# A change to a kernel

A Trainium2 kernel in raw Bass. Each change is traced through the code before it is run; then its result is given, and at the end why.

## The inputs

From the reference program:

~~~python
D_MODEL = 2048
BATCH = 1
SEQ = 256
DEPTH = 2
PLE_DIM = 256
N_EVEN = (DEPTH + 1) // 2
N_ODD = DEPTH // 2
CHUNK = 64
CONV_W = 4
EPS = 1e-6
A_DK = 128
A_WIDTH = D_MODEL // 2
A_HEADS = A_WIDTH // A_DK
A_DV = A_WIDTH // A_HEADS
A_QK = A_HEADS * A_DK
B_WIDTH = D_MODEL // 2
B_BLOCK = 128
B_BLOCKS = B_WIDTH // B_BLOCK
LRU_C = 8.0
C_DK = 128
C_DV = 256
C_WIDTH = D_MODEL
C_HEADS = C_WIDTH // C_DV
C_QK = C_HEADS * C_DK
EVEN_IN = 2 * A_QK + 2 * A_WIDTH + 2 * B_WIDTH
EVEN_MIX = A_WIDTH + B_WIDTH
ODD_IN = 2 * C_QK + 3 * C_WIDTH + 2 * C_HEADS
ODD_MIX = C_WIDTH
N_EVEN_2 = (DEPTH + 1) // 2
N_ODD_2 = DEPTH // 2
N_MEM = 256
ROPE_THETA = 500000.0
ROT_FRAC = 4
Q_BLOCK = 128
MLA_HEADS = 8
MLA_Q_RANK = 512
MLA_KV_RANK = 256
MLA_NOPE = 128
MLA_ROPE = 64
MLA_V = 128
MOBA_HEADS = 8
MOBA_DH = 128
MOBA_BLOCK = 256
MOBA_TOPK = 3
MOBA_QCHUNK = 32
SWA_HEADS = 16
SWA_KV_HEADS = 2
SWA_DH = 64
SWA_WINDOW = 128
DIL_HEADS = 6
DIL_DH = 128
MEM_HEADS = 4
MEM_DH = 128
def setup_inputs(seed=0):
    out = dict(first_inputs(seed))
    for name, value in second_inputs(seed + 1).items():
        if name != "x":
            out[name + "_2"] = value
    return out
def setup_inputs(seed=0):
    import zlib
    import numpy as np
    out = dict(_drawn_inputs(seed))
    spreads = {}
    factors = {'e_norm': 4.604,
     'a_lb_logits': 8.0,
     'a_norm': 7.356,
     'b_conv_b': 3.951,
     'b_b_r': 8.0,
     'b_b_i': 8.0,
     'o_norm': 5.548,
     'c_conv_b': 8.0,
     'c_b_i': 8.0,
     'c_norm': 8.0,
     'ple_norm': 4.487,
     'ev_norm_g_2': 8.0,
     'ev_q_norm_g_2': 8.0,
     'ev_kv_norm_g_2': 8.0,
     'ev_mem_norm_g_2': 8.0,
     'od_norm_g_2': 8.0,
     'od_sinks_2': 48.776,
     'od_mem_norm_g_2': 8.0,
     'final_norm_g_2': 7.852}
    for name, (base, spread) in spreads.items():
        noise = np.random.default_rng([zlib.crc32(name.encode()), seed]).standard_normal(out[name].shape)
        drawn = base * np.exp(spread * noise) if base else spread * noise
        out[name] = __import__('jax').numpy.asarray(drawn.astype(out[name].dtype))
    for name, factor in factors.items():
        out[name] = (out[name] * factor).astype(out[name].dtype)
    return out
~~~

## The kernel

This version passes the check below. Parts that the changes do not touch are left out, as marked.

~~~python
import numpy as np
T = 256
P = 128
D = 2048
KD = D // P
EPS = 1e-6
SLOTS = 4
RAW_SLOTS = 8
CELLS_MAX = 4
PACKED = P // 2
NEG = -1.0e30
def stage_table():
# ... lines 13 to 52 left out
def unit_cells(blocks, nb):
    n = 2 if blocks < 16 else 8 if blocks == 16 else 10
    small, more = divmod(blocks, n)
    out, k = [], 0
    for q in range(n):
        m = small + (q < more)
# ... lines 59 to 131 left out
def build(nc, A, out):
# ... lines 133 to 138 left out
    ADD, SUB, MUL, MAX = ALU.add, ALU.subtract, ALU.mult, ALU.max
# ... lines 140 to 142 left out
    with ctx:
# ... lines 144 to 165 left out
        rs = sb("rs", [P, 5, T])
        RS_LAYER, RS_PLE, RS_Q, RS_MEM, RS_FIRST = range(5)
# ... lines 168 to 172 left out
        small = sb("small", [P, 64])
# ... lines 174 to 181 left out
        ps = ctx.enter_context(nc.psum_tensor("ps", [P, 8, 512], F32))
# ... lines 183 to 211 left out
        sq_ready, sq_added, sums_ready = sem("sq_ready"), sem("sq_added"), sem("sums_ready")
        sq_folded = sem("sq_folded")
        var_ready, std_ready = sem("var_ready"), sem("std_ready")
# ... lines 215 to 254 left out
        for name, squares, additions in (("x", 8, 7), ("ple0", 8, 7), ("h1", 8, 7), ("mem", 8, 7), ("ple1", 8, 7),
                                         ("first", 16, 14), ("cq", 2, 1), ("ckv", 1, 0), ("x3", 8, 7), ("last", 8, 6)):
# ... lines 257 to 275 left out
        ROOTS = {"x": 0, "ple0": 1, "h1": 2, "mem": 3, "ple1": 4, "first": 5, "x2": 6, "cq": 7, "ckv": 8, "x3": 9,
                 "last": 10}
# ... lines 278 to 331 left out
        def wait_lo(eng, st, p, q, back=0):
# ... lines 333 to 338 left out
            last = st.pairs - 1
# ... lines 340 to 342 left out
            count = LO_COUNT[st.unit0 + last * st.upp + q]
            eng.wait_ge(lo_dve if mine else lo_pool, (p + before) * each + (count - last * each))
# ... lines 345 to 438 left out
        def _(pe):
# ... lines 440 to 508 left out
            def sums(name):
                acc, half = square_sums(name)
                if ROOTS[name] and not half:
                    pe.wait_ge(var_ready, ROOTS[name])
                pe.wait_ge(sq_folded, ROOTS[name] + 1)
                mm(ps[:, 7, half * T:half * T + T], ones[:, :], acc[:, 0, :], start=True, stop=True).then_inc(sums_ready, 1)
# ... lines 515 to 522 left out
            def turn_scale(n, *which):
                pe.wait_ge(rs_ready, n)
                for i, scale in enumerate(which):
                    for t in range(2):
                        at = T + 2 * i + t
                        ins = mm(ps[:, 7, at:at + 1], rs[:, scale, t * P:(t + 1) * P], ident[:, 0:1],
# ... lines 529 to 544 left out
            turn_scale(1, RS_LAYER)
# ... lines 546 to 620 left out
            turn_scale(2, RS_LAYER)
# ... lines 622 to 679 left out
            turn_scale(3, RS_LAYER, RS_MEM)
# ... lines 681 to 725 left out
            def attend(couples, gate, a, values_ready, memory_ready=None):
                def chunk(c):
                    p, first, last = gate_chunk(couples, c)
                    product(ST[gate], p, p % 2, units=range(first, last - int(c == len(couples) - 1)))
                scores(couples[0], memory_ready)
                chunk(0)
                for c, heads in enumerate(couples):
# ... lines 733 to 735 left out
                    else:
                        p, _, last = gate_chunk(couples, c)
                        product(ST[gate], p, p % 2, units=range(last - 1, last))
# ... lines 739 to 758 left out
            turn_scale(5, RS_LAYER)
# ... lines 760 to 767 left out
            pe.wait_ge(var_ready, ROOTS["last"])
            pe.wait_ge(sq_added, NORMS["last"][3])
            for b in range(2):
                mm(ps[:, 7, 0:T], ones[:, :], sq_sum[:, b, :], start=(b == 0), stop=False)
            for b in range(2):
                pe.wait_ge(sq_ready, NORMS["last"][2] + b)
                ins = mm(ps[:, 7, 0:T], ones[:, :], sq_own[:, b, :], start=False, stop=(b == 1))
            ins.then_inc(sums_ready, 1)
        @block.scalar
        def _(act):
# ... lines 778 to 809 left out
            def square(name, j, src, gain=None):
# ... lines 811 to 815 left out
                elif name == "last" and static and j == 7:
                    dst = sq_own
                elif static and j == 0:
                    dst = square_sums(name)[0]
                    if name != "x2":
                        act.wait_ge(var_ready, ROOTS[name])
# ... lines 822 to 830 left out
                else:
                    for b in range(2):
                        ins = af(dst[:, b, :], src[:, b, :], ACT.Square, scale=gain[:, b:b + 1])
# ... lines 834 to 836 left out
            def round_h(name, update, j, par, gain):
# ... lines 838 to 847 left out
                else:
                    for b in range(2):
                        ins = af(x[:, ds(j * 2 + b, 1), 0:T], hp[:, b:b + 1, :], ACT.Copy,
                                 scale=cols[:, ds(j * 2 + (COL_AT[gain] + b), 1)])
# ... lines 852 to 854 left out
            def gain_stream(name, j, par, src, gain):
                if not (isinstance(j, int) and j < 2):
                    act.wait_ge(x_ready, j + (XR[name] - 1))
                for b in range(2):
                    ins = af(spare(5 - par)[:, b, :], src[:, b, :], ACT.Copy,
                             scale=cols[:, ds(j * 2 + (COL_AT[gain] + b), 1)])
# ... lines 861 to 863 left out
            def root(name, which):
                act.wait_ge(var_ready, ROOTS[name] + 1)
                af(rs[:, which, :], ps[:, 6, 0:T], ACT.Abs_reciprocal_sqrt).then_inc(std_ready, 1)
# ... lines 867 to 881 left out
            af(small[:, 57:58], ones[:, 0:1], ACT.Copy)
# ... lines 883 to 886 left out
            def lru_sigmoids(n):
# ... lines 888 to 891 left out
                af(ob[:, 8 + n, :], pre[:, 0:T], ACT.Sigmoid, bias=col("b_b_r", 1, n)).then_inc(lr_act, 1)
                af(pre[:, T:2 * T], pre[:, T:2 * T], ACT.Sigmoid, bias=col("b_b_i", 1, n)).then_inc(lr_act, 1)
            def ein_behind(p, par, q):
                if (p, q) == (2, 2):
                    root("x", RS_LAYER)
                if (p, q) == (3, 1):
                    act.wait_ge(par_in, 1)
                    af(small[:, 0:24], small[:, 0:24], ACT.Exp).then_inc(par_exp, 1)
# ... lines 900 to 902 left out
                if p == 9:
# ... lines 904 to 908 left out
                    af(ps[:, 4 + q // 2, q % 2 * T:(q % 2 + 1) * T], r, ACT.Tanh,
                       scale=small[:, 40 + q:41 + q]).then_inc(lr_th, 1)
                    act.wait_ge(lr_th, q + 1)
                    af(r, r, ACT.Exp, scale=small[:, 48 + q:49 + q]).then_inc(lr_a, 1)
# ... lines 913 to 930 left out
            def hgrn_inputs(p, par, q):
                if p == 0 and 1 <= q <= 4:
# ... lines 933 to 935 left out
                    af(spare(4 + c), w[:, 8 + 2 * c:10 + 2 * c, :], ACT.Sigmoid, scale=-1.0).then_inc(hg_sig, 1)
# ... lines 937 to 941 left out
                if 0 <= hd < 8:
                    act.wait_ge(hg_sig, 9 + hd // 2)
                    af(w[:, 8 + hd, :], spare(4 + hd // 2)[:, hd % 2, :], ACT.Ln, bias=small[:, 24 + hd:25 + hd],
                       scale=small[:, 32 + hd:33 + hd]).then_inc(hg_logf, 1)
# ... lines 946 to 955 left out
            def head_roots(c):
                r = w[:, 8 + 2 * c:10 + 2 * c, :]
                act.wait_ge(hn_sums, c + 1)
                step(af(r, spare(HN_BANK[c]), ACT.Abs_reciprocal_sqrt, bias=small[:, 56:57], scale=1.0 / P))
# ... lines 960 to 1043 left out
            def tail(l, norm, gain):
# ... lines 1045 to 1057 left out
                def gate_norm(p, par, q):
                    if isinstance(p, int) and p == 0:
                        if q == 3:
                            round_h(None, so.name, 7, 1, None)
                        if q == 5:
                            root(ple.name, RS_PLE)
# ... lines 1064 to 1092 left out
            def oqk_behind(p, par, q):
                if isinstance(p, int):
                    end_of_gate(p, q, ST["gate0"], "h1", "o_norm")
                    if p == 1 and q == 4:
                        root("h1", RS_LAYER)
# ... lines 1098 to 1104 left out
            def mg_behind(p, par, q):
                if p == 0 and q == 4:
                    conv_sigmoid(7, 1)
                if p == 0 and q == 10:
                    act.wait_ge(mg_in, 1)
                    af(w[:, 36, :], w[:, 36, :], ACT.Exp, scale=-1.0).then_inc(mg_exp, 1)
# ... lines 1111 to 1122 left out
                if p == 1 and q == 13:
                    act.wait_ge(mg_g, 2)
                    af(small[:, 0:16], ps[:, 7, 0:16], ACT.Copy).then_inc(mg_gcols, 1)
# ... lines 1126 to 1128 left out
            stage("ogz", count=4, peel=4, behind=lambda p, par, q: root("mem", RS_MEM) if (p, q) == (2, 6) else None)
# ... lines 1130 to 1143 left out
            for hd in range(8):
                gates_chunk(3 * hd)
                act.wait_ge(ml_mask, hd + 1)
                for kt in range(2):
                    af(sm[:, 0, kt, kt * P:T], sm[:, 0, kt, kt * P:T], ACT.Exp, scale=-1.0,
                       bias=small[:, 8 * kt + hd:8 * kt + hd + 1]).then_inc(ml_e, 1)
                act.wait_ge(ml_s, hd + 1)
                af(ps[:, 5, T:2 * T], ps[:, 5, T:2 * T], ACT.Exp, scale=-2.0).then_inc(ml_e, 1)
# ... lines 1152 to 1157 left out
                af(w[:, 41, :], ps[:, 7, 0:T], ACT.Square, scale=float(np.sqrt(EPS))).then_inc(ml_e, 1)
# ... lines 1159 to 1163 left out
                af(w[:, 41, :], ps[:, 5, 0:T], ACT.Abs_reciprocal_sqrt).then_inc(ml_std, 1)
# ... lines 1165 to 1178 left out
            def evc_behind(p, par, q):
                end_of_gate(p, q, ST["gate1"], "first", "ev_norm")
                if (p, q) == (1, 4):
                    root("first", RS_FIRST)
                if (p, q) == (1, 6):
                    root("x2", RS_LAYER)
                if (p, q) in MEMORY_AT:
                    memory_stream(MEMORY_AT.index((p, q)))
            def rank_gain(name, j, bank, after):
                act.wait_ge(x_ready, after)
                act.wait_ge(pair_out, STORED["evc"] + j + 1)
                for b in range(2):
                    gain = col("ev_q_norm", 1, 2 * j + b) if name == "cq" else col("ev_kv_norm", 1, b)
                    ins = af(spare(bank)[:, b, :], w[:, 29 + 2 * j + b, :], ACT.Copy, scale=gain)
# ... lines 1193 to 1204 left out
            def rank_roots(p, par, q):
                if q == 4:
                    square("ckv", 0, w[:, 33:35, :])
                if q == 11:
                    root("cq", RS_Q)
                if q == 14:
                    root("ckv", RS_KV)
# ... lines 1212 to 1218 left out
            def exps(heads, a, which=(0, 1)):
                for i in which:
                    hd = heads[i]
                    act.wait_ge(at_neg, a + i + 1)
                    s4 = small[:, 16 * i:16 * i + 16]
                    for qt in range(2):
                        probs = ps[:, 4 + i, qt * T:qt * T + keys(hd, qt)]
                        ins = af(probs, probs, ACT.Exp, bias=s4[:, qt:qt + 1],
# ... lines 1227 to 1229 left out
                    if hd["sink"] is not None:
                        ins = af(s4[:, 4:6], s4[:, 0:2], ACT.Exp, bias=col("sinks", 1, hd["sink"]))
# ... lines 1232 to 1241 left out
            def attend(couples, gate, a, then):
                st = ST[gate]
                def chunk(c, start, end):
                    p, first, last = gate_chunk(couples, c)
                    for q in range(first, last)[start:end]:
                        rounded(st, p, q)
                def sigmoid(p):
                    act.wait_ge(pair_out, st.pair0 + p + 1)
                    af(gs[:, (st.pair0 + p) % 2, :, :], ps[:, banks(st, p), 0:T], ACT.Sigmoid).then_inc(g_sig, 1)
                chunk(0, 0, 4)
                exps(couples[0], a, (0,))
                chunk(0, 4, 5)
                exps(couples[0], a, (1,))
                chunk(0, 5, 8)
                for c, heads in enumerate(couples):
                    p, _, last = gate_chunk(couples, c)
                    for start, end in ((0, 2), (2, 4)):
                        if c + 1 < len(couples):
                            chunk(c + 1, start, end)
                        else:
                            for q in range(start, end):
                                rounded(ST[then], 0, q)
                        if start == 0:
                            turned_copy(heads, a + 2 * c)
                    if last == st.upp and heads[0]["sink"] is None:
                        sigmoid(p)
                    if c + 1 < len(couples):
                        for i in range(2):
                            chunk(c + 1, 4 + i, 5 + i)
                            exps(couples[c + 1], a + 2 * c + 2, (i,))
                        if last == st.upp and heads[0]["sink"] is not None:
                            sigmoid(p)
                        chunk(c + 1, 6, 8)
            attend(MLA_COUPLES, "evgate_a", 0, "evmoba")
            stage("evmoba", done=4)
            stage("evmobav", peel=2)
            stage("evmemq", peel=2)
            attend(MOBA_COUPLES, "evgate_b", 8, "evout")
            def evout_behind(p, par, q):
                if q == 5 and not (isinstance(p, int) and p == 0):
                    round_h("x3", "evout", p - 1, par + 1, "od_norm")
                if start_of(p, q, 8):
                    act.wait_ge(at_done, 20)
                    act.dma_start(rope[:], A["rope_od"]).then_inc(rope_loaded, 32)
                    for j in range(2):
                        stream("mem3", j, j)
            def memory3(j, par):
                if isinstance(j, int) and j < 2:
                    act.wait_ge(stream_loaded[par], 16 * ((STREAM["mem3"] + j) // 2 + 1))
                else:
                    act.wait_ge(stream_loaded[par], (j - par) * 8 + 16 * ((STREAM["mem3"] + par) // 2 + 1))
                gain_stream("mem3", j, par, sm[:, par, :, :], "od_mem_norm")
            def x3_norm(p, par, q):
                if isinstance(p, int) and p == 0 and q == 5:
                    round_h("x3", "evout", 7, 1, "od_norm")
                if isinstance(p, int) and p == 1 and q == 3:
                    root("x3", RS_LAYER)
                if q == 7:
                    if isinstance(p, int) and p == 1:
                        act.wait_ge(sq_added, NORMS["x3"][3])
                    memory3(p, par)
                    act.wait_ge(gained, p + (GAIN["mem3"] + 1))
                    stream("mem3", p + 2, par)
            def last_norm(p, par, q):
                if q == 5 and not (isinstance(p, int) and p == 0):
                    square_last(p - 1)
                    gain_last(p - 1)
            def square_last(j):
                act.wait_ge(pair_out, j + (ST["odout"].pair0 + 1))
                square("last", j, h[:, ds(j * 2, 2), :])
            def gain_last(j):
                act.wait_ge(sq_ready, j + (NORMS["last"][0] + 1))
                for b in range(2):
                    ins = af(h[:, ds(j * 2 + b, 1), :], h[:, ds(j * 2 + b, 1), :], ACT.Copy,
                             scale=cols[:, ds(j * 2 + (COL_AT["final_norm_2"] + b), 1)])
                    if b == 0:
                        step.post(ins)
                ins.then_inc(h_gained, 1)
            stage("evout", done=4, behind=evout_behind, peel=3)
            stage("odin", count=6, peel=2, behind=x3_norm)
            stage("odin", first=6, count=8, peel=2, behind=lambda p, par, q: memory3(p, par) if q == 7 else None)
            stage("odin", first=8, peel=2)
            stage("odkey")
            stage("odv")
            stage("odw")
            stage("odmemq", peel=2)
            stage("odmem", peel=2)
# ... lines 1329 to 1338 stand in the diff
                if b == 0:
                    step.post(ins)
            ins.then_inc(h_gained, 1)
        @block.vector
        def _(dve):
            step = Steps(dve, dve_step)
            tt, ts, stt, cp = (nc.vector.tensor_tensor, nc.vector.tensor_scalar, nc.vector.scalar_tensor_tensor,
                               nc.vector.tensor_copy)
            def split(src, gain, x, kt, count):
                if gain is not None:
                    step(tt(tb[:, :, :], src, wide(gain, 2), MUL))
                    src = tb[:, :, :]
                hi = x[:, ds(kt, 2), 0:T]
                step(cp(hi, src))
                tt(x[:, ds(kt, 2), T:2 * T], src, hi.bitcast(F32), SUB).then_inc(x_ready, 1)
                dve.wait_ge(x_ready, count)
            def lower(st, p, par):
                if isinstance(p, int) and p < st.lo_from:
                    return
                assert isinstance(p, int) or loop_first[0] >= st.lo_from or not st.lo_dve
                for q in st.lo_dve:
                    at, slot, n, unit, _ = unit_of(st, p, par, q)
                    dve.wait_ge(act_rounded, unit + 1)
                    tt(w_lo[:, slot, 0:n], raw[:, at, 0:n], w_hi[:, slot, 0:n].bitcast(F32), SUB).then_inc(lo_dve, 1)
            def halves_of(st, p, par):
                if st.name == "ein" and isinstance(p, int) and p == 0:
                    dve.wait_ge(unit_used, FRONT.index((0, st.upp - 1)) + 1)
                else:
                    dve.wait_ge(unit_used, p * st.upp + (st.unit0 + st.upp))
                return ps[:, banks(st, par), 0:T], ps[:, banks(st, par), T:2 * T]
            def sums_of(st, p, par):
                a, b = halves_of(st, p, par)
                n = b.shape[1]
                step(ts(tb[:, 0:n, :], b, 1.0, None, MUL))
                step(tt(a, a, tb[:, 0:n, :], ADD))
                return a
            def take(st, p, par, dst, scale):
                tt(dst, sums_of(st, p, par), along(rs[:, scale, :], st.nb), MUL).then_inc(pair_out, 1)
            def store(name, buf, at, scale, first=0, count=None, adding=None, behind=0):
                st = ST[name]
                def pair(p, par):
                    dst = buf[:, ds(p * st.nb + at, st.nb), :]
                    lower(st, p, par)
                    take(st, p, par, dst, scale)
                    if adding:
                        add_squares(adding, p - behind)
                count = st.pairs if count is None else count
                peel = max(first, min(count, st.lo_from)) if st.lo_dve else first
                for p in range(first, peel):
                    pair(p, p % st.turn)
                pairs_loop(dve, count, pair, peel, steps=step, per=2, turn=st.turn)
                dve.wait_ge(pair_out, STORED[name] + count)
            def root(name, which, width):
                half = square_sums(name)[1]
                dve.wait_ge(sums_ready, ROOTS[name] + (2 if name in ("first", "cq") else 1))
                ts(ps[:, 6, 0:T], ps[:, 7, half * T:half * T + T], 1.0 / width, EPS, MUL, ADD).then_inc(var_ready, 1)
                dve.wait_ge(std_ready, ROOTS[name] + 1)
                newton(rs[:, which, :], ps[:, 6, 0:T], ps[:, 6, T:2 * T], name in ("x", "h1", "ckv", "x3"))
            def add_squares(name, j):
                at, added, _, _ = NORMS[name]
                n, second = (2, int(name == "x2")) if name in ("first", "x2") else (1, 0)
                acc = square_sums(name)[0]
                dve.wait_ge(sq_ready, j * n + (at + second + 1))
                tt(acc, acc, sq_second if second else sq_next, ADD).then_inc(sq_added, 1)
                dve.wait_ge(sq_added, j * n + (added + second + 1 - n))
            def fold_squares(name):
                acc = square_sums(name)[0]
                if name == "ckv":
                    dve.wait_ge(sq_ready, NORMS["ckv"][2])
                tt(acc[:, 0, :], acc[:, 0, :], acc[:, 1, :], ADD).then_inc(sq_folded, 1)
            def lower_x(src, x, kt, count, gain=None):
                hi, lo = (x[:, ds(kt, 2), half * T:(half + 1) * T] for half in range(2))
                if gain is None:
                    tt(lo, src, hi.bitcast(F32), SUB).then_inc(x_ready, 1)
                else:
                    for b in range(2):
                        one = (x[:, ds(kt + b, 1), half * T:(half + 1) * T] for half in range(2))
                        hi, lo = one
                        ins = stt(lo, src[:, b:b + 1, :], cols[:, ds(kt + (COL_AT[gain] + b), 1)], hi.bitcast(F32),
                                  MUL, SUB)
# ... lines 1419 to 1427 left out
            def newton(r, v, t, tell=False):
                step(tt(t, v, r, MUL))
                step(stt(t, t, -0.5, r, MUL, MUL))
                if tell:
                    told[0] += 1
                    stt(r, t, 1.5, r, ADD, MUL).then_inc(rs_ready, 1)
                    dve.wait_ge(rs_ready, told[0])
                else:
                    step(stt(r, t, 1.5, r, ADD, MUL))
# ... lines 1437 to 1441 left out
            def log1p(y, zs, p, bank=6):
# ... lines 1443 to 1450 left out
                for k in range(9, 0, -1):
                    step(stt(p, p, 1.0 / (2 * k + 1), zz, ADD, MUL))
                step(stt(p, p, 1.0, z, ADD, MUL))
# ... lines 1454 to 1465 left out
            root("x", RS_LAYER, D)
            dve.wait_ge(cols_loaded, 16)
            l0, l1, lam = col("a_lb0"), col("a_lb1"), col("b_lambda")
            oml = small[:, 32:40]
            r_, ig = ob[:, 8:16, :], ob[:, 16:24, :]
            y_lru = w[:, 32:40, :]
            def bounds_in():
                step(tt(small[:, 24:32], l0, l1, MAX))
                step(tt(small[:, 0:8], l0, small[:, 24:32], SUB))
                step(tt(small[:, 8:16], l1, small[:, 24:32], SUB))
                step(stt(small[:, 40:48], lam, -1.0, lam, MUL, MAX))
                ts(small[:, 16:24], small[:, 40:48], -1.0, None, MUL).then_inc(par_in, 1)
            def bounds_out():
                dve.wait_ge(par_exp, 1)
                step(tt(small[:, 8:16], small[:, 0:8], small[:, 8:16], ADD))
                step(nc.vector.reciprocal(small[:, 8:16], small[:, 8:16]))
                step(tt(small[:, 24:32], small[:, 0:8], small[:, 8:16], MUL))
                step(ts(small[:, 32:40], small[:, 24:32], -1.0, 1.0, MUL, ADD))
                log1p(small[:, 16:24], small[:, 0:8], small[:, 40:48], 5)
                step(ts(small[:, 0:8], lam, -1.0, 0.0, MUL, MAX))
                step(tt(small[:, 40:48], small[:, 40:48], small[:, 0:8], ADD))
                step(ts(small[:, 40:48], small[:, 40:48], 8.0, None, MUL))
                ts(small[:, 48:56], small[:, 40:48], -1.0, None, MUL).then_inc(par_done, 1)
                step(tt(col("ev_norm"), col("ev_norm"), col("final_norm"), MUL))
            def convolve_block(n):
# ... lines 1491 to 1495 left out
                for k in (2, 1):
                    s = 3 - k
                    step(stt(acc[:, s:T], xb_[:, 0:T - s], tap(k), acc[:, s:T], MUL, ADD))
                step.post(stt(xc[:, 3:T], xb_[:, 0:T - 3], tap(0), acc[:, 3:T], MUL, ADD))
# ... lines 1500 to 1504 left out
            def values(name, p, scale, *runs):
# ... lines 1506 to 1508 left out
                for t in range(2):
                    at = 0
                    for k, (block, n) in enumerate(runs):
                        ins = ts(w[:, block:block + n, t * P:(t + 1) * P],
                                 ps[:, 2 * par + t, at * P:(at + n) * P].rearrange("p (a b) -> p a b", b=P),
                                 rst[:, scale + t:scale + t + 1], None, MUL)
# ... lines 1515 to 1525 left out
            for p in range(12):
                at = 32 + 2 * p if p < 4 else 2 * p - 8
                if p:
                    take(ST["ein"], p, p % 2, w[:, at:at + 2, :], RS_LAYER)
                    dve.wait_ge(pair_out, STORED["ein"] + p + 1)
                if p == 1:
                    dve.wait_ge(pair_out, STORED["ein"] + 1)
                    step(tt(w[:, 32:34, :], w[:, 32:34, :], along(rs[:, RS_LAYER, :], 2), MUL))
# ... lines 1534 to 1553 left out
                if p == 9:
                    for c in range(4):
                        dve.wait_ge(lr_th, 2 * c + 2)
                        dve.wait_ge(lr_sq, c + 1)
                        stt(spare(4 + c), ob[:, 24 + 2 * c:26 + 2 * c, :], 1.0, spare(4 + c), ADD, MUL).then_inc(lr_fix, 1)
# ... lines 1559 to 1584 left out
            def differences(g, level):
# ... lines 1586 to 1598 left out
                else:
                    def last(c):
                        return bv[:, :, 64 * c + 63:64 * c + 64].to_broadcast([P, n, 64])
                    step.post(cp(ev[:, :, 128:192], bv[:, :, 128:192]))
                    step.post(tt(ev[:, :, 192:256], bv[:, :, 192:256], last(2), ADD))
                    step.post(tt(ev[:, :, 64:128], last(1), bv[:, :, 64:128], SUB))
                    step(tt(ev[:, :, 0:64], last(0), bv[:, :, 0:64], SUB))
                    ins = tt(ev[:, :, 0:64], ev[:, :, 0:64], last(1), ADD)
# ... lines 1607 to 1643 left out
            def results(slot):
                p = ZX_END.get(slot - 1)
                if p is not None:
                    buf, at = (w, 24) if p < 2 else (ob, 28) if p < 6 else (w, 16)
                    store("einz", buf, at, RS_LAYER, p, p + 1)
            def mixed(g, k):
                dve.wait_ge(hn_gate, 2 * g + k + 1)
                for j in range(2):
                    hd = 4 * g + 2 * k + j
                    ins = stt(w[:, hd, :], spare(6 + k)[:, j, :], col("a_norm", 1, hd), w[:, 24 + hd, :], MUL, MUL)
# ... lines 1654 to 1656 left out
            def head_out(c):
                v, r, yc = spare(HN_BANK[c]), w[:, 8 + 2 * c:10 + 2 * c, :], w[:, 2 * c:2 * c + 2, :]
                dve.wait_ge(hn_std, c + 1)
                step(stt(v, v, P * EPS, roots_squared(c), ADD, MUL))
                step(stt(v, v, -3.0 * P, r, ADD, MUL))
                dve.wait_ge(hn_mix, c + 1)
                stt(v, v, -0.5 / P, yc, MUL, MUL).then_inc(hn_y, 1)
# ... lines 1664 to 1671 left out
            step(nc.vector.memset(small[:, 56:57], EPS))
# ... lines 1673 to 1710 left out
            store("einz", w, 16, RS_LAYER, 7, 8)
# ... lines 1712 to 1731 left out
            def tail(l, x_h, x_next, gain_next, x_next_buf):
# ... lines 1733 to 1747 left out
                root(f"ple{l}", RS_PLE, D)
                sg = ST[f"gate{l}"]
                def gate_pair(p, par, pl=w, pl_at=16):
# ... lines 1751 to 1755 left out
                    for b in range(2):
                        step.post(stt(a[:, b:b + 1, :], a[:, b:b + 1, :],
# ... lines 1758 to 1760 left out
                    step(tt(a, a, along(rs[:, RS_PLE, :], 2), MUL))
# ... lines 1762 to 1779 left out
            root("h1", RS_LAYER, D)
            def convolve(p, par):
                for b in range(2):
# ... lines 1783 to 1786 left out
                    for k in (2, 1):
                        sh = 3 - k
                        step(stt(acc[:, :, sh:T], src[:, :, 0:T - sh], tap(k), acc[:, :, sh:T], MUL, ADD))
                    stt(acc[:, :, 3:T], src[:, :, 0:T - 3], tap(0), acc[:, :, 3:T], MUL, ADD).then_inc(cv_pre, 1)
# ... lines 1791 to 1795 left out
            def oqk_pair(p, par):
                take(ST["oqk"], p, par, w[:, ds(p * 2, 2), :], RS_LAYER)
# ... lines 1798 to 1814 left out
            tt(w[:, 32:33, :], a, along(rs[:, RS_LAYER, :], 1), MUL).then_inc(pair_out, 1)
# ... lines 1816 to 1820 left out
            stt(t1, gx, -1.0, gx, MUL, MAX).then_inc(mg_in, 1)
# ... lines 1822 to 1847 left out
            store("ogz", oa, 0, RS_LAYER, 0, 2)
            root("mem", RS_MEM, D)
            store("ogz", oa, 0, RS_LAYER, 2, 3)
# ... lines 1851 to 1858 left out
            for hd in range(8):
# ... lines 1860 to 1862 left out
                store("ogz", oa, 0, RS_LAYER, 3 + 3 * hd // 2, 4 + 3 * hd // 2)
# ... lines 1864 to 1866 left out
                step.post(stt(pt[:, 0, 0, :], ps[:, 4, 0:T], float(P) ** -0.5, sm[:, 0, 0, :], MUL, MUL))
                stt(pt[:, 0, 1, P:T], ps[:, 4, T + P:2 * T], float(P) ** -0.5, sm[:, 0, 1, P:T], MUL,
# ... lines 1869 to 1877 left out
                step(ts(den, den, DEN_MAX, EPS, ALU.min, MUL))
                dve.wait_ge(ml_sq, hd + 1)
                tt(pt[:, 1, 0, :], pt[:, 1, 0, :], pt[:, 1, 1, :], ADD).then_inc(ml_sq_sum, 1)
                if hd % 2:
                    store("ogz", oa, 0, RS_LAYER, 3 + (3 * hd + 1) // 2, 4 + (3 * hd + 1) // 2)
                dve.wait_ge(ml_e, 4 * hd + 4)
                step(stt(w[:, 43, :], den, 1.0 / DEN_MAX, r, MAX, MAX))
                dve.wait_ge(ml_sums, hd + 1)
                stt(v, ps[:, 7, T:2 * T], 1.0 / (2 * P), w[:, 43, :], MUL, ADD).then_inc(ml_var, 1)
                dve.wait_ge(ml_std, hd + 1)
                newton(r, v, t)
                for b in range(2):
                    ins = stt(w[:, 16 + 2 * hd + b, :], ps[:, 6, b * T:(b + 1) * T], col("c_norm", 1, 2 * hd + b), r,
# ... lines 1891 to 1895 left out
            store("ogz", oa, 0, RS_LAYER, 15, 16)
# ... lines 1897 to 1901 left out
            root("first", RS_FIRST, D)
            rf, rl, v, t = rs[:, RS_FIRST, :], rs[:, RS_LAYER, :], ps[:, 6, 0:T], ps[:, 6, T:2 * T]
            step(tt(v, ps[:, 7, T:2 * T], rf, MUL))
            step(stt(v, v, 1.0 / D, rf, MUL, MUL))
            ts(v, v, EPS, None, ADD).then_inc(var_ready, 1)
            dve.wait_ge(std_ready, ROOTS["x2"] + 1)
            step(tt(t, v, rl, MUL))
            step(stt(t, t, -0.5, rl, MUL, MUL))
            step(stt(t, t, 1.5, rl, ADD, MUL))
            told[0] += 1
            tt(rl, t, rf, MUL).then_inc(rs_ready, 1)
            dve.wait_ge(rs_ready, told[0])
            for p in range(3):
                store("evc", w, 29, RS_LAYER, p, p + 1)
# ... lines 1916 to 1920 left out
            def rope_tables(kind, scale, n=1):
                t = rope[:, kind:kind + n, :, :].rearrange("p a b c -> p (a b) c")
                step(tt(t, t, along(rs[:, scale, :], 2 * n), MUL))
# ... lines 1924 to 1943 left out
            step(tt(a, a, along(rs[:, RS_LAYER, :], 1), MUL))
# ... lines 1945 to 1957 left out
            root("cq", RS_Q, 512)
            root("ckv", RS_KV, 256)
# ... lines 1960 to 1962 left out
            for p in range(6):
# ... lines 1964 to 1967 left out
                tt(w[:, 2 * p - 4:2 * p - 2, :], one_bank(uq, p), along(rs[:, RS_Q, :], 2), MUL).then_inc(pair_out, 1)
                dve.wait_ge(pair_out, uq.pair0 + p + 1)
            turned_scale(4, RST_KV)
            for p in range(4):
                ukv, at = ST["ukv"], 12 + 2 * p
                dve.wait_ge(unit_used, ukv.unit0 + (p + 1) * ukv.upp)
                tt(w[:, at:at + 2, :], one_bank(ukv, p), along(rs[:, RS_KV, :], 2), MUL).then_inc(pair_out, 1)
# ... lines 1975 to 1977 left out
            def softmax_in(heads, a):
                for i, hd in enumerate(heads):
                    s4 = small[:, 16 * i:16 * i + 16]
                    dve.wait_ge(at_s, a + i + 1)
                    top, negate = (s4[:, 0:2], True) if hd["sink"] is None else (ps[:, 4 + i, P:P + 2], False)
                    if hd["mask"] is None:
                        step(ts(ps[:, 4 + i, :], ps[:, 4 + i, :], hd["scale"], None, MUL))
                        ins = nc.vector.tensor_reduce(top, spare(4 + i), AX, MAX, negate=negate)
                    else:
                        for qt in range(2):
                            n = keys(hd, qt)
                            of = ps[:, 4 + i, qt * T:qt * T + n]
                            step.post(stt(of, of, hd["scale"], masks[:, hd["mask"], qt, 0:n], MUL, ADD))
# ... lines 1991 to 2002 left out
            def softmax_out(heads, a):
                for i, hd in enumerate(heads):
                    s4 = small[:, 16 * i:16 * i + 16]
# ... lines 2006 to 2030 left out
            def gate_scale(st, p, a):
                tt(a, a, along(rs[:, RS_LAYER, :], 2), MUL).then_inc(pair_out, 1)
# ... lines 2033 to 2044 left out
            def attend(couples, gate, a, x_at, x_count):
# ... lines 2046 to 2049 left out
                for c, heads in enumerate(couples):
                    p, _, last = gate_chunk(couples, c)
                    gated, with_sink = last == st.upp, heads[0]["sink"] is not None
# ... lines 2053 to 2066 left out
                        unsplit = None
                    if gated:
                        dve.wait_ge(at_done, a + 2 * c + 2)
                        gate_product(st, p, heads[-1]["gate"])
                        if with_sink and couples[c + 1][0]["sink"] is not None:
                            unsplit = p
                        else:
                            gate_split(st, p, x_at + 2 * p, x_count + p + 1)
            rope_tables(1, RS_LAYER)
            attend(MLA_COUPLES, "evgate_a", 0, 0, XR["y2"])
            for p in range(8):
                lower(ST["evmoba"], p, p % 2)
                take_rope(ST["evmoba"], p, w[:, 2 * p:2 * p + 2, :], 1, 16)
            for p in range(2):
                values("evmobav", p, RST_X2, (16 + 4 * p, 4))
            store("evmemq", w, 24, RS_LAYER)
            attend(MOBA_COUPLES, "evgate_b", 8, 8, XR["y2"] + 4)
            def add_out(name, x_next, gain):
                st = ST[name]
                def pair(p, par):
                    lower(st, p, par)
                    hp = h[:, ds(p * 2, 2), :]
                    if x_next:
                        for b in range(2):
                            step.post(stt(hp[:, b:b + 1, :], hp[:, b:b + 1, :],
                                          cols[:, ds(p * 2 + (COL_AT["final_norm"] + b), 1)],
                                          rs[:, RS_FIRST:RS_FIRST + 1, :], MUL, MUL))
                        step.wait()
                    a, b = halves_of(st, p, par)
                    step(tt(hp, b, hp, ADD))
                    if x_next:
                        tt(a, a, hp, ADD).then_inc(new_h, 1)
                        dve.wait_ge(hi_ready, p + (HN[name] + 1))
                        lower_x(a, xa, p * 2, p + (XR[x_next] + 1), gain)
                        if isinstance(p, int) and p == 0:
                            dve.wait_ge(sq_ready, NORMS[norm][0] + 1)
                        else:
                            add_squares(norm, p)
                        ts(hp, a, 1.0, None, MUL).then_inc(pair_out, 1)
                    else:
                        tt(hp, a, hp, ADD).then_inc(pair_out, 1)
                        if not (isinstance(p, int) and p < 2) and not (isinstance(p, int) and p == 7):
                            add_squares(norm, p - 1)
                norm = x_next or "last"
                pair(0, 0)
                pair(1, 1)
                pairs_loop(dve, 8 if x_next else 7, pair, 2, steps=step, per=4 if x_next else 1, turn=st.turn)
                if not x_next:
                    add_squares(norm, 6)
                    bank = banks(st, 1).start
                    for b in range(2):
                        hb = h[:, 14 + b, :]
                        dve.wait_ge(unit_used, st.unit0 + 7 * st.upp + (5, 10)[b])
                        step(tt(hb, ps[:, bank + b, T:2 * T], hb, ADD))
                        tt(hb, ps[:, bank + b, 0:T], hb, ADD).then_inc(pair_out, 1)
            add_out("evout", "x3", "od_norm")
            fold_squares("x3")
            odin = ST["odin"]
            first = sums_of(odin, 0, 0)
            root("x3", RS_LAYER, D)
            dve.wait_ge(rope_loaded, 32)
            rope_tables(0, RS_LAYER)
            for p in range(10):
                lower(odin, p, p % 2)
                if 0 < p < 8:
                    split_gained("mem3", p, p % 2, xb)
                if p == 0:
                    take_rope(odin, p, w[:, 0:2, :], 0, 8, first)
                    split_gained("mem3", 0, 0, xb)
                else:
                    at = 2 * p + 2 * int(p > 3)
                    take_rope(odin, p, w[:, at:at + 2, :], int(p > 3), 16 if p > 3 else 8)
                if p == 2:
                    rope_tables(1, RS_LAYER)
            take_rope(ST["odkey"], 0, w[:, 8:9, :], 0, 8)
            turned_scale(5, RST_X3)
            values("odv", 0, RST_X3, (22, 4))
            values("odw", 0, RST_X3, (26, 2), (9, 1))
            store("odmemq", w, 28, RS_LAYER)
            store("odmem", w, 32, RS_MEM)
# ... lines 2147 to 2153 stand in the diff
def _head(qk, v, o, mask, scale, gate=None, sink=None):
    return dict(qk=qk, v=v, o=o, mask=mask, scale=scale, gate=gate, sink=sink)
def _couples(heads):
    return [heads[i:i + 2] for i in range(0, len(heads), 2)]
PE_ORDER = np.arange(64).reshape(2, 2, 16).transpose(1, 0, 2).reshape(-1)
MLA_COUPLES = _couples([
    _head([(i, 12 + i, 0, 128), (8 + i // 2, (28, 43)[i % 2], 0, 128)], (20 + i, 0, 128, 0), i, 1, 192.0 ** -0.5,
          gate=(i - 1, i) if i % 2 else None) for i in range(8)])
MOBA_COUPLES = _couples([
    _head([(i, 8 + i, 0, 128)], (16 + i, 0, 128, 0), i, 1, 128.0 ** -0.5,
          gate=(i - 1, i) if i % 2 else None) for i in range(8)] + [
    _head([(24 + i, 35 + i, 0, 128)], (39 + i, 0, 128, 0), 24 + i, None, 128.0 ** -0.5,
          gate=(24 + i - 1, 24 + i) if i % 2 else None) for i in range(4)])
OD_COUPLES = _couples([
    _head([(j, 8, 64 * g, 64)], (9, 64 * g, 64, 64 * g), j, 2, 64.0 ** -0.5, sink=j + 8 * g,
          gate=(j - 1, j) if j % 2 and g else None) for j in range(8) for g in range(2)] + [
    _head([(10 + i, 16 + i, 0, 128)], (22 + i, 0, 128, 0), 10 + i, 3, 128.0 ** -0.5,
          gate=(10 + i - 1, 10 + i) if i % 2 else None) for i in range(6)] + [
    _head([(28 + i, 32 + i, 0, 128)], (36 + i, 0, 128, 0), 28 + i, None, 128.0 ** -0.5,
          gate=(28 + i - 1, 28 + i) if i % 2 else None) for i in range(4)])
def keys(hd, qt):
    return P if hd["mask"] is not None and qt == 0 else T
def first_query(hd, kt):
    return P if hd["mask"] is not None and kt == 1 else 0
def gate_chunk(couples, c):
    shared = [h[-1]["gate"] is None for h in couples]
    p = sum(h[-1]["gate"] is not None for h in couples[:c])
    if shared[c]:
        return p, 0, 4
    if c and shared[c - 1]:
        return p, 4, 8
    return p, 0, 8
def constants():
    f = np.float32
    ident = np.eye(P, dtype=f)
    gsel = np.zeros((P, 2, P), f)
    for i in range(8):
        gsel[ROW_I + i, 0, i] = 1.0
        gsel[ROW_F + i, 1, i] = -1.0
    pos = np.arange(T)
    q, k = pos[:, None], pos[None, :]
    def rows(m):
        return m.reshape(2, P, T).transpose(1, 0, 2)
    causal = np.where(k <= q, 0.0, NEG)
    swa = np.where((q - k >= 0) & (q - k <= 127), 0.0, NEG)
    hits = ((q >= k) & (q - k <= 128)).astype(int)
    for dil in (4, 16):
        hits = hits + ((q >= k) & ((q - k) % dil == 0) & ((q - k) // dil <= 128))
    dil = np.where(hits > 0, np.log(np.maximum(hits, 1)), NEG)
    mlstm = np.where(q >= k, -NEG, 0.0) * (q != k)
    mlstm = np.where(k >= q, 0.0, -NEG)
    masks = np.stack([rows(mlstm), rows(causal), rows(swa), rows(dil)], 1).astype(f)
    s, t = np.arange(P)[:, None], np.arange(P)[None, :]
    lvl = np.zeros((P, 4, 2, P), f).reshape(P, 8, P)
    lvl[:, 0, :] = s == t
    for level in range(1, 8):
        size = 2 ** level
        lvl[:, level, :] = (s // size == t // size) & (s % size < size // 2) & (t % size >= size // 2)
    def rope(width, dim, order=None):
        inv = (f(1.0) / np.power(f(500000.0), np.arange(0, dim, 2, dtype=f) / f(dim))).astype(f)
        ang = (np.arange(T, dtype=f)[:, None] * inv[None, :]).astype(f)
        c, sn = np.cos(ang).astype(f).T, np.sin(ang).astype(f).T
        cos, sin = np.ones((P, T), f), np.zeros((P, T), f)
        for at in range(0, P, width):
            hf = dim // 2
            cos[at:at + hf] = c
            cos[at + hf:at + dim] = c
            sin[at:at + hf] = -sn
            sin[at + hf:at + dim] = sn
        table = np.stack([cos, sin], 1)
        return table if order is None else table[np.concatenate([order, width + order])]
    kinds = [rope(64, 64, PE_ORDER), rope(128, 32), rope(64, 16), rope(128, 32)]
    out = dict(ident=ident, gsel=gsel, masks=masks, lvl=lvl.reshape(P, 4, T))
    for name, a, b in (("ev", 0, 1), ("od", 2, 3)):
        out["rope_" + name] = np.stack([kinds[a], kinds[b]], 1)
    return out
def channel_cols(v):
    v = np.asarray(v)
    return np.ascontiguousarray(v.reshape(-1, P).T)
def token_blocks(x):
# ... lines 2234 to 2248 left out
def layout(i):
# ... lines 2250 to 2281 left out
    W["ogz"] = o[:, 4096:8192].reshape(D, 2, 8, 256).transpose(0, 2, 1, 3).reshape(D, 4096)
    g = np.zeros((D, PACKED), np.float32)
# ... lines 2284 to 2309 left out
def kernel(**inputs):
# ... lines 2311 to 2321 left out
    return got.transpose(1, 0, 2).reshape(D, T).T.reshape(1, T, D)
~~~

## The check

Each version is built for the chip and then run in the instruction-level simulator with its race detector on. The run must end, and the outputs must be finite and agree with the reference within bounds. A version can fail by a data race, a semaphore race, a deadlock, NaN or inf, wrong values, a read of memory that it has not written, or a refusal by the build. The simulator fills memory that was never written with NaN and refuses most reads of bytes that still belong to an earlier tile.

## Change 1, to the kernel above

~~~diff
--- before.py
+++ after.py
@@ -1329,10 +1329,13 @@
             stage("odmemv")
             attend(OD_COUPLES, "odgate", 20, "odout")
             stage("odout", done=4, behind=last_norm, peel=3)
+            af(small[:, 57:58], small[:, 56:57], ACT.Abs_reciprocal_sqrt)
             for b in range(2):
                 act.wait_ge(pair_out, ST["odout"].pair0 + 8 + b)
                 af(sq_own[:, b, :], h[:, 14 + b, :], ACT.Square).then_inc(sq_ready, 1)
-            root("last", RS_LAYER)
+            act.wait_ge(sums_ready, ROOTS["last"] + 1)
+            af(rs[:, RS_LAYER, :], ps[:, 7, 0:T], ACT.Abs_reciprocal_sqrt, bias=small[:, 56:57],
+               scale=1.0 / D).then_inc(std_ready, 1)
             act.wait_ge(sq_ready, NORMS["last"][2] + 1)
             for b in range(2):
                 ins = af(h[:, 14 + b, :], h[:, 14 + b, :], ACT.Copy, scale=col("final_norm_2", 1, 14 + b))
@@ -2147,7 +2150,11 @@
             values("odmemv", 0, RST_MEM, (36, 4))
             attend(OD_COUPLES, "odgate", 20, 0, XR["y3"])
             add_out("odout", None, "final_norm_2")
-            root("last", RS_LAYER, D)
+            rl, total, t = rs[:, RS_LAYER, :], ps[:, 7, 0:T], ps[:, 6, T:2 * T]
+            dve.wait_ge(std_ready, ROOTS["last"] + 1)
+            step(stt(t, total, D * EPS, rl, ADD, MUL))
+            step(stt(t, t, -0.5 / D, rl, MUL, MUL))
+            step(stt(rl, t, 1.5, rl, ADD, MUL))
             for k, (a, b) in enumerate(OUT_PIECES):
                 dve.wait_ge(h_gained, b // 2)
                 tt(h[:, a:b, :], h[:, a:b, :], along(rs[:, RS_LAYER, :], b - a), MUL).then_inc(h_ready, 1)
~~~

### Trace

1. The hunks.
   - Hunk 1, scalar queue: adds a one-column `Abs_reciprocal_sqrt` from `small[:, 56:57]` to `small[:, 57:58]`. It replaces `root("last", RS_LAYER)` by a wait on `sums_ready` and an activation that reads `ps[:, 7, 0:T]` directly, writes `rs[:, RS_LAYER, :]` and increments `std_ready`.
   - Hunk 2, vector queue: drops `root("last", RS_LAYER, D)`, including its `sums_ready` wait, its write of `ps[:, 6, 0:T]` and its `var_ready` increment. It adds a wait on `std_ready` and three stepped instructions over `ps[:, 7, 0:T]`, `ps[:, 6, T:2 * T]` and `rs`.

2. Does column 56 hold EPS at the end? The writer is `step(nc.vector.memset(small[:, 56:57], EPS))`. Apart from the new warming instruction, which writes column 57, later printed writers of `small` are `small[:, 0:16]` in `mg_behind` and the softmax slices `s4 = small[:, 16 * i:16 * i + 16]`, i = 0 or 1, so columns 0 to 31. The bounds code reaches 48:56 and comes earlier. Nothing printed overwrites 56. `head_roots` already uses it as a bias. Omitted lines could hold another writer; none is printed. The memset is stepped and far ahead of DVE's `pair_out` increments that ACT has awaited.

3. The warming instruction computes 1/sqrt(1e-6) = 1000, which is finite. Column 57 was last seen written by `af(small[:, 57:58], ones[:, 0:1], ACT.Copy)` on the same engine, with very many awaited ACT instructions between. No printed reader of 57 exists, so its missing increment harms nothing.

4. Semaphore values. `ROOTS["last"]` is 10, so both new waits ask for 11.
   - `sums_ready`: the eleven names x, ple0, h1, mem, ple1, first, x2, cq, ckv, x3, last give 11 only after PE's `ins.then_inc(sums_ready, 1)`. The removed root waited for the same 11.
   - `std_ready`: ten before, and the new activation gives 11.
   - `var_ready`: now stops at 10. PE's closing wait is `pe.wait_ge(var_ready, ROOTS["last"])`, which is 10. The wait for 11 sat inside ACT's `root`, also removed. Nothing is starved.

5. Is there a cycle? ACT posts both `sq_own` squares with `sq_ready` before waiting on `sums_ready`. PE needs `sq_added`, which DVE gives by `add_squares(norm, 6)` inside `add_out`, and those two squares. The squares need `pair_out` 8+b, also from `add_out`. DVE then waits for ACT's `std_ready`. The chain runs one way. The later `h_gained` work comes after it on ACT, as before.

6. ACT may now overwrite `rs[:, RS_LAYER, :]` earlier, since DVE no longer signals first. Are old readers finished? DVE readers in the odd layer are the `newton` in `root("x3", RS_LAYER, D)` (each instruction waited for), `rope_tables` (stepped), the takes, and `gate_scale`, whose `tt` itself increments `pair_out`. `add_out("odout", None, ...)` skips the `if x_next` branch and reads no `rs`. ACT has waited for `ST["odout"].pair0 + 8 + b`, up to pair0+9, which only DVE's last adds provide, behind all of those. PE's `turn_scale(5, ...)` read precedes DVE's `turned_scale(5, RST_X3)`. The overwrite is ordered.

7. PSUM bank 7. PE writes it, ACT reads after `sums_ready` 11, DVE reads after `std_ready` 11, which is attached to ACT's reading instruction and so marks its completion. The Trainium skill's PSUM page makes even read against read on one bank an error; here the two reads are serialized. DVE touches no printed bank 7 bytes between its last `odout` add and the wait. ACT's following work is on `h` only.

8. Bank 6, upper half: previously `t` of `newton` in the same place. DVE's direct wait on PE is gone, yet `std_ready` 11 implies ACT saw `sums_ready` 11, so every earlier PE write is behind it. The first stt writes t whole before the second reads it, so no unwritten bytes are read.

9. Operand legality. Each stt has one PSUM tensor input (`total` or `t`) and SBUF `rl`; the skill's PSUM page allows one PSUM tensor input. All are fp32 [128, 256]. The activation has a [P,1] bias and immediate scale, the form `head_roots` uses.

10. Arithmetic. ACT gives r = rsqrt(total/D + EPS) = rsqrt(v). DVE: t = (total + D·EPS)·r = D·v·r; t = t·(-0.5/D)·r = -0.5·v·r²; rl = (t + 1.5)·r. That is the Newton step of the old `newton`. Each instruction goes through `step`, which also guards the `h` products that read rl in place.

11. Weighing: no printed line shows a fault. The riskiest new access is ACT's early write of `rs[:, RS_LAYER, :]`, closed by `act.wait_ge(pair_out, ST["odout"].pair0 + 8 + b)`; next is the shared bank 7 read, closed by `dve.wait_ge(std_ready, ROOTS["last"] + 1)`. The remaining doubt is an omitted writer of column 56. The forecast is a pass.

Verdict before the run: it passes the check (chance of passing: 93 in 100).

### Result

The version passed the check. It also gave the right result on a Trainium2 chip.

## Why change 1 passed

A near version failed with a data race:

~~~text
PsumBankConflict: PSUM bank conflict (core 0): Activation READ(ps) and the earlier DVE READ(ps) both use PSUM bank 7, partitions 0-31, and nothing orders them: the earlier instruction is DVE instruction #1822 and engine Activation is only synchronized with DVE instructions through #1821.
[cut]
~~~

From that version to this one:

~~~diff
--- before.py
+++ after.py
@@ -2151,5 +2151,9 @@
             attend(OD_COUPLES, "odgate", 20, 0, XR["y3"])
             add_out("odout", None, "final_norm_2")
-            root("last", RS_LAYER, D)
+            rl, total, t = rs[:, RS_LAYER, :], ps[:, 7, 0:T], ps[:, 6, T:2 * T]
+            dve.wait_ge(std_ready, ROOTS["last"] + 1)
+            step(stt(t, total, D * EPS, rl, ADD, MUL))
+            step(stt(t, t, -0.5 / D, rl, MUL, MUL))
+            step(stt(rl, t, 1.5, rl, ADD, MUL))
             for k, (a, b) in enumerate(OUT_PIECES):
                 dve.wait_ge(h_gained, b // 2)
~~~

The place most likely to break is PSUM bank 7. Both ACT and DVE now read the sums in `ps[:, 7, 0:T]`: ACT in its new `Abs_reciprocal_sqrt`, DVE in `step(stt(t, total, D * EPS, rl, ADD, MUL))`. The message's rule is that two engines on one bank and the same partitions must be ordered, even if both only read. The PSUM skill page agrees: ScalarE-read with VectorE-read on one bank and quadrant raised `PSUM_COLLISION` on trn2, mostly with wrong data.

Here `dve.wait_ge(std_ready, ROOTS["last"] + 1)` asks for 11. That increment is attached to ACT's reading activation, so it fires on completion and DVE reads afterwards.

The near version kept `root("last", RS_LAYER, D)` on DVE. That code waits only for `sums_ready` and reads bank 7 in `ts(ps[:, 6, 0:T], ps[:, 7, ...])` before its own `std_ready` wait. ACT waited for the same `sums_ready` value, so PE released both readers at once. The message's DVE #1822 is likely that `ts`, and #1821, up to which ACT was ordered, likely the last `odout` add that increments `pair_out`.

In the older pairing the order came from ACT's `var_ready` wait, with ACT reading bank 6. The `std_ready` wait also delivers ACT's value in `rs` before DVE refines it.

The trace in hindsight. The forecast was right. Step 7 decided it: it named the read against read on bank 7 and closed it with the `std_ready` wait, the very order the near version lacked. The counts hold: eleven roots give 11 on `sums_ready` and `std_ready`, `var_ready` stops at 10, and `odout` ends at pair0 + 9. Step 2 rested on left-out lines for other writers of column 56; the correct result shows no harm from one. Step 6 leaned on the left-out body of `turned_scale` for PE's earlier read of `rs`; the race-free pass supports that ordering in the simulator. The chip's right result is a separate run of this version; no chip run of the near version is shown.

To carry over. When a change lets a second engine read a PSUM bank directly instead of a copy made by the first, check that one engine's read waits until the other's read is complete, for instance, as here, on a semaphore attached to that read; a shared wait on the producer orders neither reader against the other.
